# A change to a kernel

A Trainium2 kernel in raw Bass. Each change is traced through the code before it is run; then its result is given, and at the end why.

## The inputs

From the reference program:

~~~python
D_MODEL = 1024
BATCH = 1
SEQ = 256
DEPTH = 2
D_FF = 2816
FFN_RES_SCALE = 0.5
RMS_EPS = 1e-6
PLE_DIM = 256
QBLK = 128
A_HEADS = 8
A_KV_HEADS = 2
A_GROUP = A_HEADS // A_KV_HEADS
A_HEAD_DIM = 64
WINDOW = 128
B_HEADS = 8
B_Q_LORA = 256
B_KV_LORA = 128
B_NOPE_DIM = 64
B_ROPE_DIM = 32
B_V_DIM = 64
ROPE_THETA = 10000.0
C_HEADS = 16
C_HEAD_DIM = 64
FORGET_BIAS_CENTER = 3.0
N_EVEN = (DEPTH + 1) // 2
N_ODD = DEPTH // 2
EVEN_IN_SPLITS = (A_HEADS * A_HEAD_DIM, A_KV_HEADS * A_HEAD_DIM, A_KV_HEADS * A_HEAD_DIM, B_Q_LORA, B_KV_LORA, B_ROPE_DIM)
EVEN_IN_DIM = A_HEADS * A_HEAD_DIM + 2 * A_KV_HEADS * A_HEAD_DIM + B_Q_LORA + B_KV_LORA + B_ROPE_DIM
EVEN_MIX_DIM = A_HEADS * A_HEAD_DIM + B_HEADS * B_V_DIM
ODD_MIX_DIM = C_HEADS * C_HEAD_DIM
ODD_IN_DIM = 3 * ODD_MIX_DIM + C_HEADS
DEPTH_2 = 1
N_MEM = 256
EPS = 1e-6
NEG = -1e30
MOBA_HEADS = 8
MOBA_HD = 64
MOBA_WIDTH = MOBA_HEADS * MOBA_HD
MOBA_BLOCK = 256
MOBA_TOPK = 3
Q_CHUNK = 128
GMLP_GROUPS = 8
def setup_inputs(seed=0):
    out = dict(first_inputs(seed))
    for name, value in second_inputs(seed + 1).items():
        if name != "x":
            out[name + "_2"] = value
    return out
def setup_inputs(seed=0):
    import zlib
    import numpy as np
    out = dict(_drawn_inputs(seed))
    spreads = {}
    factors = {'ple_norm': 2.811,
     'ev_sinks': 3.7,
     'ev_cq_norm': 4.412,
     'ev_ckv_norm': 3.123,
     'norm_mix_g_2': 4.866,
     'gmlp_norm_g_2': 8.0,
     'norm_xa_g_2': 8.0,
     'norm_mem_g_2': 8.0,
     'norm_ffn_g_2': 30.88,
     'final_g_2': 31.968}
    for name, (base, spread) in spreads.items():
        noise = np.random.default_rng([zlib.crc32(name.encode()), seed]).standard_normal(out[name].shape)
        drawn = base * np.exp(spread * noise) if base else spread * noise
        out[name] = __import__('jax').numpy.asarray(drawn.astype(out[name].dtype))
    for name, factor in factors.items():
        out[name] = (out[name] * factor).astype(out[name].dtype)
    return out
~~~

## The kernel

This version passes the check below. Parts that the changes do not touch are left out, as marked.

~~~python
from contextlib import ExitStack
import concourse.bass as bass
from concourse import mybir
import numpy as np
F32 = mybir.dt.float32
F32R = mybir.dt.float32r
U32 = mybir.dt.uint32
BF16 = mybir.dt.bfloat16
F16 = mybir.dt.float16
ACT = mybir.ActivationFunctionType
ALU = mybir.AluOpType
AX = mybir.AxisListType.X
# ... lines 13 to 34 left out
LEAD = 2
# ... lines 36 to 110 left out
def build(nc, a, stop=None):
    with ExitStack() as ctx:
# ... lines 113 to 116 left out
        pe_done, act_done = Signal(sem("pe_done")), Signal(sem("act_done"))
        dve_done, pool_done = Signal(sem("dve_done")), Signal(sem("pool_done"))
# ... lines 119 to 144 left out
        with nc.sbuf_tensor("rounded", [P, 14336], F32R) as rounded:
            pass
        arena = sb("arena", [17408])
# ... lines 148 to 190 left out
        g0, m0 = first["gmlp"], first["xkv"]
        stored[g0:g0 + 2], stored[m0:m0 + 2] = [m0, m0 + 1], [g0, g0 + 1]
# ... lines 193 to 205 left out
        def split_hi(act, u):
            if u < N_UNITS and u not in plain:
                act.wait_ge(unit_loaded[u % RING], 16 * (u // RING + 1))
                if u >= RING:
                    act.wait_ge(*pe_done["used", u - RING])
                act.activation(w_hi[:, u % RING, :, :], raw[:, u % RING, :, :], ACT.Copy).then_inc(*act_done.mark("w_hi", u))
# ... lines 212 to 707 left out
        def tensor_turn(pe, key, src, rows, i, m, b, free=()):
# ... lines 709 to 714 left out
            last.then_inc(*pe_done.mark("turn", key, i))
        def turned_out(e, by, key, i, places, b, scale):
            e.wait_ge(*pe_done["turn", key, i])
# ... lines 718 to 1321 left out
            dve.tensor_scalar(nz, z, -1.0, None, ALU.mult).then_inc(*dve_done.mark("forget", "minus"))
            dve.wait_ge(*dve_done["forget", "minus"])
            dve.tensor_tensor(nz, z, nz, ALU.min).then_inc(*dve_done.mark("forget", "below"))
            dve.wait_ge(*dve_done["forget", "below"])
            dve.tensor_scalar(z, z, 0.0, None, ALU.min).then_inc(*dve_done.mark("forget", "low"))
            dve.wait_ge(*dve_done["forget", "low"])
            dve.wait_ge(*act_done["forget", "ln"])
            dve.tensor_tensor(lf, z, lf, ALU.subtract).then_inc(*dve_done.mark("forget", "logf"))
            split_lo(dve, o0 + 3 + LEAD)
            out_c(dve, 1, 1)
            dve.wait_ge(*pe_done["forget", 2])
            sums = shaped(bank[0][:, 0:NT * HEADS_C], NT, HEADS_C, 1)
            dve.tensor_scalar(q_in[:, :, :, DC + 1:], sums, 1.0 / SC, None, ALU.mult).then_inc(*dve_done.mark("forget", "q"))
            dve.tensor_scalar(k_in[:, :, :, DC:DC + 1], sums, -1.0, None, ALU.mult).then_inc(*dve_done.mark("forget", "k"))
            split_lo(dve, o0 + 4 + LEAD)
            split_lo(dve, o0 + 5 + LEAD)
            out_c(dve, 1, 2)
            for j in range(1, 8, 2):
                _, name, i, b, scale, dst = turn_c(0, j)
                turned_out(dve, 1, name, i, whole(dst, i, 2, WC), b, scale)
            for s in range(N_CHAIN):
                att_c[1].vector_step(dve, s - 8)
                att_c[0].vector_step(dve, s)
                if s < 6:
                    split_lo(dve, o0 + 6 + s + LEAD)
                    if s % 2:
                        out_c(dve, 1, 3 + s // 2)
                if 6 <= s < 10:
                    _, name, i, _, scale, dst = turn_c(1, s - 2)
                    turned_out(dve, 1, name, i, whole(dst, i, 2, WC), 7, scale)
                if s == N_CHAIN - 2:
                    split_lo(dve, first["od_out"] + LEAD)
            vector_project_to_h(dve, "mix1", first["od_out"], KC, hand, begun=True, ahead=1)
        def vector_project_to_h(dve, stage, u0, chunks, hand, begun=False, ahead=0):
            per = chunks // UB
            for i in range(ahead, per):
                split_lo(dve, u0 + i + LEAD)
            vector_to_h(dve, stage, 0, begun)
            for i in range(per - 1):
                split_lo(dve, u0 + per + i + LEAD)
            hand()
            vector_to_h(dve, stage, 1)
            split_lo(dve, u0 + 2 * per - 1 + LEAD)
        def pool_odd(pool):
            pool.wait_ge(*dve_done["o_lo", "B", 7])
            pool.dma_start(f_raw, a["w_f"]).then_inc(wf_loaded, 16)
            pool.dma_start(bf, a["b_f"].partition_broadcast(P)).then_inc(bf_loaded, 16)
            pool.memset(q_in[:, :, :, DC:DC + 1], 1.0 / SC)
            pool.memset(k_in[:, :, :, DC + 1:], 1.0).then_inc(*pool_done.mark("cleared", "odd"))
        qk, values_m, gates = view(0, NT, 2 * HEADS_M, DM), view(2048, NT, HEADS_M, DM), view(4096, NT, 2 * D)
        uv = view(8192, NT, 2 * G_W)
        qt_m, kt_m = (shaped(rounded[:, at:at + HEADS_M * T], HEADS_M, T) for at in (10240, 12288))
        k_low_m = shaped(rounded[:, 0:HEADS_M * T], HEADS_M, T)
        ex_m = view(14336, 3, BLK)
        wm, g_row, between_row = shaped(one_j, G_GRP, P), one_i[:, D:D + G_W], one_i[:, 0:D]
        flat_qk = qk.rearrange("p t h d -> p t (h d)")
        memory = view(10240, NT, D)
        kn, vn = view(0, NT, 512), view(1024, NT, 512)
        att_m = Attention("M", HEADS_M, up_to, lambda hd, n: qt_m[:, hd, n * P:(n + 1) * P], lambda hd: kt_m[:, hd, :],
                          lambda hd, t: values_m[:, t, hd, :], a_at(), None, ex_m, diagonal=True, more=view(3072, 2, BLK), paired=6,
                          k_low=lambda hd: k_low_m[:, hd, :])
        PAIRS_M = ((4, 5), (6, 7), (4, 5), (6, 7), (6, 7), (4, 5), (6, 7), (6, 7), (6, 7))
        def turn_m(j):
            i = 2 * (j % 2)
            if j < 2:
                return (lambda t, x: flat_qk[:, t, x * P:(x + 1) * P]), "qm", i
            return (lambda t, x: flat_qk[:, t, 512 + x * P:512 + (x + 1) * P]), "km", i
        def half_rows(half):
            return slice(half * 64, (half + 1) * 64)
        def heads_m(j, half):
            return slice(4 * (j % 2) + half, 4 * (j % 2) + 4, 2)
        def turned_m(j, half):
            return bank[j][half_rows(half), :].rearrange("p (x t) -> p x t", x=2)
        def scalar_turned_m(act, j):
            _, name, i = turn_m(j)
            act.wait_ge(*pe_done["turn", name, i])
            for half in range(2):
                dst = (qt_m, kt_m)[j // 2][half_rows(half), heads_m(j, half), :]
                last = act.activation(dst, turned_m(j, half), ACT.Copy, scale=1.0 if j // 2 else DM ** -0.5)
            last.then_inc(*act_done.mark("turned_hi", j))
        def vector_turned_m(dve, j):
            dve.wait_ge(*act_done["turned_hi", j])
            if j // 2:
                dve.wait_ge(*pe_done["turn", "km", 2])
            for half in range(2):
                heads = heads_m(j, half)
                if j // 2:
                    last = dve.tensor_tensor(k_low_m[half_rows(half), heads, :], turned_m(j, half),
                                             f32(kt_m[half_rows(half), heads, :]), ALU.subtract)
                else:
                    last = dve.scalar_tensor_tensor(qt_m[half_rows(1 - half), heads, :], turned_m(j, half), DM ** -0.5,
                                                    f32(qt_m[half_rows(half), heads, :]), ALU.mult, ALU.subtract)
            last.then_inc(*dve_done.mark("turned_lo", j))
        def pool_turned_m(pool, j):
            for dst, made in ((kt_m, act_done["turned_hi", j]), (k_low_m, dve_done["turned_lo", j])):
                pool.wait_ge(*made)
                for half in range(2):
                    last = pool.tensor_copy(dst[half_rows(1 - half), heads_m(j, half), :],
                                            f32(dst[half_rows(half), heads_m(j, half), :]))
            last.then_inc(*pool_done.mark("twice", j))
        def v_at(t):
            return uv[:, t, 512:1024]
        def mem_chunk(t, k):
            return memory[:, t, k * P:(k + 1) * P]
        def uv_chunk(t, k):
            return uv[:, t, k * P:(k + 1) * P]
        def gates_chunk(t, k):
            return gates[:, t, k * P:(k + 1) * P]
        MIX2_BANKS = (6, 7, 0, 1)
        def mix2(k):
            return gain("mix2", k)
        def tensor_moba_lift(pe, prev, part):
            wait_h(pe, prev, part)
            for i in (2 * part, 2 * part + 1):
                tensor_lift(pe, "mix2", h_chunk, 2 * i, KC, MIX2_BANKS[i])
        def scalar_moba_lift(act, part):
            if part == 0:
                act.wait_ge(*dve_done["both_gains"])
            for i in (2 * part, 2 * part + 1):
                scalar_lift(act, "mix2", 2 * i, KC, MIX2_BANKS[i], mix2, x_hi)
        def vector_moba_lift(dve, part):
            if part == 0:
                at_mix, at_first = GAINS["mix2"][0], GAINS["final"][0]
                dve.tensor_tensor(gains[:, at_mix:at_mix + KC], gains[:, at_mix:at_mix + KC], gains[:, at_first:at_first + KC],
                                  ALU.mult).then_inc(*dve_done.mark("both_gains"))
                dve.wait_ge(*dve_done["both_gains"])
            for i in (2 * part, 2 * part + 1):
                vector_lift(dve, "mix2", 2 * i, KC, MIX2_BANKS[i], mix2, x_hi, x_lo)
        MB_BANKS = ((0, 1), (4, 5))
        def spatial(b):
            both = bank[6 + b].rearrange("p (t c) -> p t c", t=NT)
            for g in range(4 * b, 4 * b + 4):
                yield g, both[:, :, g % 4 * 64:(g % 4 + 1) * 64], uv[:, :, 512 + g * 64:576 + g * 64]
        def tensor_moba(pe, prev, hand):
            m0, mo, gm, kv, o2 = (first[n] for n in ("in2", "moba", "gmlp", "xkv", "out2"))
            def unit(i):
                n, k0, u = i // 2, 4 * (i % 2), m0 + crossed(i)
                take(pe, u)
                if n >= 2 and not k0:
                    pe.wait_ge(*act_done["m", (0, 1, 3, 2, 4, 6, 7)[n - 2]])
                    if n in (2, 3, 5):
                        pe.wait_ge(*dve_done["m", (0, 1, 3, 2)[n - 2]])
                tensor_unit(pe, u, x_at(), KC, range(k0, k0 + 4), PAIRS_M[n], BLK,
                            ready=(lambda k: begin_lift(pe, "mix2", k)) if n == 0 else None,
                            between=(lambda: tensor_moba_lift(pe, prev, 1)) if i == 0 else None, name=("m", n) if k0 else None)
# ... lines 1467 to 1473 stand in the diff
            for signal, name in ((act_done, ("m", 2)), (dve_done, ("m", 2)), (dve_done, ("turned_lo", 0)), (dve_done, ("turned_lo", 2)),
                                 (pool_done, ("twice", 2))):
                pe.wait_ge(*signal[name])
            for s in range(9):
                if s == 1:
                    pe.wait_ge(*dve_done["turned_lo", 1])
                if s == 2:
                    pe.wait_ge(*dve_done["turned_lo", 3])
                    pe.wait_ge(*pool_done["twice", 3])
                if s == 5:
                    pe.wait_ge(*act_done["m", 5])
                att_m.tensor_step(pe, s)
                unit(9 + s)
            att_m.tensor_weights(pe, 7)
            att_m.tensor_values(pe, 4)
            att_m.tensor_values(pe, 5)
            def out_part(n, t, cs=range(UB)):
                for c in cs:
                    pe.wait_ge(*dve_done["o_lo", "M", UB * t + c])
                    last = product(pe, bank[MB_BANKS[n][t]][:, :], (mo + n) % RING, c, BLK, a_hi[:, c, t * P:(t + 1) * P],
                                   a_lo[:, c, t * P:(t + 1) * P], c == 0, c == UB - 1)
                if cs[-1] == UB - 1:
                    last.then_inc(*pe_done.mark("block", "ma", n, t))
            take(pe, mo)
            out_part(0, 0)
            att_m.tensor_values(pe, 6)
            att_m.tensor_values(pe, 7)
            out_part(0, 1, range(0, 2))
            take(pe, mo + 1)
            pe.wait_ge(*dve_done["o_lo", "M", 6])
            out_part(1, 0)
            out_part(0, 1, range(2, 4))
            pe_done.also("used", mo)
            out_part(1, 1)
            pe_done.also("used", mo + 1)
            pe.wait_ge(*act_done["m", 8])
            pe.wait_ge(*dve_done["v_normed", 1])
            for b in range(2):
                for g, psum, place in spatial(b):
                    last = pe.matmul(psum, wm[:, g, :], place, start=True, stop=True)
                last.then_inc(*pe_done.mark("spatial", b))
            pe.wait_ge(mem_loaded, 16)
            for i in range(4):
                if i >= 2:
                    pe.wait_ge(*act_done["z", i - 2])
                tensor_lift(pe, "mem", mem_chunk, 2 * i, KC, (2, 3, 6, 7)[i])
            def lift_uz():
                for i in range(2):
                    pe.wait_ge(*dve_done["uz", 1])
                    tensor_lift(pe, "uz", uv_chunk, 2 * i, 4, (6, 7)[i])
            def memory_half(n, u, meanwhile=None):
                for i in range(2):
                    take(pe, u + i)
                    tensor_unit(pe, u + i, x_at(), KC, range(4 * i, 4 * i + 4), ((4, 5), (0, 1))[n], BLK,
                                ready=(lambda k: begin_lift(pe, "mem", k)) if n == 0 else None, name=("mem", n) if i else None)
                    if i == 0 and meanwhile:
                        meanwhile()
            pe.wait_ge(*dve_done["weighed", "ma", 1])
            memory_half(0, gm, lift_uz)
            for n in range(2):
                take(pe, kv + n)
                if n == 1:
                    pe.wait_ge(*act_done["kv_mem", 0])
                    pe.wait_ge(*dve_done["kv_mem", 0])
                tensor_unit(pe, kv + n, a_at(), 4, range(4), MB_BANKS[n], BLK,
                            ready=(lambda k: begin_lift(pe, "uz", k)) if n == 0 else None, name=("mb", n))
            def lift_gates(part):
                pe.wait_ge(*dve_done["weighed", "mb", part])
                for i in (0, 1):
                    tensor_lift(pe, "gates", gates_chunk, 4 * part + 2 * i, KC, (6, 7, 2, 3)[2 * part + i])
            pe.wait_ge(*dve_done["weighed", "mb", 0])
            memory_half(1, kv + 2, lambda: lift_gates(0))
            for n in range(2):
                for i in range(2):
                    u = o2 + 2 * n + i
                    if n and i:
                        hand()
                    take(pe, u)
                    if i == 0 and n == 0:
                        pe.wait_ge(*dve_done["weighed", "mb", 1])
                    elif i == 0:
                        pe.wait_ge(*act_done["kv_mem", 1])
                        pe.wait_ge(*dve_done["kv_mem", 1])
                    tensor_unit(pe, u, x_at(), KC, range(4 * i, 4 * i + 4), ((4, 5), (0, 1))[n], BLK,
                                ready=(lambda k: begin_lift(pe, "gates", k)) if n == 0 else None,
                                between=(lambda: lift_gates(1)) if n == 0 and i == 0 else None,
                                name=("out2", n) if i else None)
        def out_m(e, t, n):
            e.wait_ge(*pe_done["block", "m", n, t])
            psum = bank[PAIRS_M[n][t]][:, :]
            if n < 2:
                last = scale_out(e, t, psum, flat_qk[:, t, n * BLK:(n + 1) * BLK])
            elif n == 2:
                last = values_out(e, t, psum, values_m[:, t, :, :])
            elif n < 5:
                last = e.activation(uv[:, t, (n - 3) * BLK:(n - 2) * BLK], psum, ACT.Gelu_apprx_tanh, scale=rstd(t))
            else:
                last = e.activation(gates[:, t, (n - 5) * BLK:(n - 4) * BLK], psum, ACT.Sigmoid, scale=rstd(t))
            return last
        def scalar_moba(act, prev, hand):
            m0, mo, gm, kv, o2 = (first[n] for n in ("in2", "moba", "gmlp", "xkv", "out2"))
            split_hi(act, m0 + LEAD)
            scalar_moba_lift(act, 1)
            wait_h(act, prev, 1)
            scalar_squares(act, "final1", h_tile, D, 40)
            split_hi(act, m0 + 1 + LEAD)
            act.wait_ge(*dve_done["h_normed"])
            scalar_squares(act, "mix2", h_tile, D, 0)
            split_hi(act, m0 + 2 + LEAD)
            act.wait_ge(*dve_done["rstd_both"])
            out_m(act, 0, 0).then_inc(*act_done.mark("m", 0))
            split_hi(act, m0 + 3 + LEAD)
            out_m(act, 0, 1).then_inc(*act_done.mark("m", 1))
            split_hi(act, m0 + 4 + LEAD)
            split_hi(act, m0 + 5 + LEAD)
            out_m(act, 0, 2).then_inc(*act_done.mark("m", 2))
            split_hi(act, m0 + 6 + LEAD)
            split_hi(act, m0 + 7 + LEAD)
# ... lines 1592 to 1606 stand in the diff
                        last.then_inc(*act_done.mark("m", 4 + s // 2))
            act.wait_ge(*act_done["m", 8])
            scalar_squares(act, "v", v_at, G_W, 24)
            split_hi(act, mo + LEAD)
            split_hi(act, mo + 1 + LEAD)
            for b in range(2):
                act.wait_ge(*pe_done["spatial", b])
                for g, psum, place in spatial(b):
                    last = act.activation(place, psum, ACT.Identity, bias=gains[:, GAINS["bs"][0] + g:GAINS["bs"][0] + g + 1])
                last.then_inc(*act_done.mark("z", b))
            for i in range(4):
                scalar_lift(act, "mem", 2 * i, KC, (2, 3, 6, 7)[i], lambda k: gain("mem", k), x_hi)
            act.wait_ge(*act_done["square", "v", 1])
            scalar_squares(act, "mem", lambda t: memory[:, t, :], D, 32)
            split_hi(act, gm + LEAD)
            for i in range(2):
                scalar_lift(act, "uz", 2 * i, 4, (6, 7)[i], None, a_hi)
            split_hi(act, gm + 1 + LEAD)
            act.wait_ge(*pool_done["rstd", "mem"])
            out_mem(act, 0, 0)
            for i in range(3):
                split_hi(act, kv + i + LEAD)
            for i in (0, 1):
                scalar_lift(act, "gates", 2 * i, KC, (6, 7)[i], None, x_hi)
            split_hi(act, kv + 3 + LEAD)
            out_mem(act, 0, 1)
            split_hi(act, o2 + LEAD)
            for i in (2, 3):
                scalar_lift(act, "gates", 2 * i, KC, (2, 3)[i - 2], None, x_hi)
            for i in (1, 2):
                split_hi(act, o2 + i + LEAD)
            hand()
            split_hi(act, o2 + 3 + LEAD)
        def out_mem(e, t, n):
            e.wait_ge(*pe_done["block", "mem", n, t])
            scale_out(e, t, bank[((4, 5), (0, 1))[n][t]][:, :], (kn, vn)[n][:, t, :],
                      32).then_inc(*(act_done, dve_done)[t].mark("kv_mem", n))
        def vector_moba(dve, hand):
            m0, mo, gm, kv, o2 = (first[n] for n in ("in2", "moba", "gmlp", "xkv", "out2"))
            split_lo(dve, m0 + LEAD)
            vector_moba_lift(dve, 1)
            vector_mean(dve, "final1", D, 40)
            dve.wait_ge(*pool_done["rstd", "final1"])
            dve.wait_ge(between_loaded, 16)
            for t in range(NT):
                dve.scalar_tensor_tensor(h[:, t, :], h[:, t, :], rstd(t, 40), between_row, ALU.mult,
                                         ALU.mult).then_inc(*dve_done.mark("h_normed"))
            split_lo(dve, m0 + 1 + LEAD)
            vector_mean(dve, "mix2", D, 0)
            dve.wait_ge(*pool_done["rstd", "mix2"])
            dve.tensor_tensor(small[:, 4:6], small[:, 4:6], small[:, 44:46], ALU.mult).then_inc(*dve_done.mark("rstd_both"))
            split_lo(dve, m0 + 2 + LEAD)
            dve.wait_ge(*dve_done["rstd_both"])
            out_m(dve, 1, 0).then_inc(*dve_done.mark("m", 0))
            split_lo(dve, m0 + 3 + LEAD)
            out_m(dve, 1, 1).then_inc(*dve_done.mark("m", 1))
            split_lo(dve, m0 + 4 + LEAD)
            dve.wait_ge(*act_done["m", 1])
            dve.wait_ge(*dve_done["m", 1])
            rotate(dve, "m", qk[:, :, :, 0:32], qk[:, :, :, 32:64], *trig("trig_m", DM // 2, 2 * HEADS_M),
                   shaped(arena[:, 13312:14336], NT, 16, 32), shaped(arena[:, 14336:15360], NT, 16, 32))
            split_lo(dve, m0 + 5 + LEAD)
# ... lines 1669 to 1681 stand in the diff
            dve.tensor_tensor(wm, wm, const("tri").unsqueeze(1).broadcast_to([P, G_GRP, P]),
                              ALU.mult).then_inc(*dve_done.mark("masked"))
            vector_mean(dve, "v", G_W, 24)
            dve.wait_ge(*pool_done["rstd", "v"])
            dve.wait_ge(gmlp_g_loaded, 16)
            for t in range(NT):
                dve.scalar_tensor_tensor(v_at(t), v_at(t), rstd(t, 24), g_row, ALU.mult,
                                         ALU.mult).then_inc(*dve_done.mark("v_normed", t))
            def weigh(key, first_col, n):
                for t in range(NT):
                    place = gates[:, t, first_col + n * BLK:first_col + (n + 1) * BLK]
                    dve.wait_ge(*pe_done["block", key, n, t])
                    dve.tensor_tensor(place, bank[MB_BANKS[n][t]][:, :], place,
                                      ALU.mult).then_inc(*dve_done.mark("weighed", key, n))
                    if first_col:
                        into = gates[:, t, n * BLK:(n + 1) * BLK]
                        dve.wait_ge(*dve_done["weighed", key, n])
                        dve.tensor_tensor(into, into, place, ALU.add).then_inc(*dve_done.mark("weighed", key, n))
            dve.wait_ge(*act_done["m", 8])
            for n in range(2):
                split_lo(dve, mo + n + LEAD)
                weigh("ma", 0, n)
            for i in range(4):
                vector_lift(dve, "mem", 2 * i, KC, (2, 3, 6, 7)[i], lambda k: gain("mem", k), x_hi, x_lo)
            for t in range(NT):
                dve.wait_ge(*act_done["z", 1])
                dve.tensor_tensor(uv[:, t, 0:512], uv[:, t, 0:512], v_at(t), ALU.mult).then_inc(*dve_done.mark("uz", t))
            vector_mean(dve, "mem", D, 32)
            split_lo(dve, gm + LEAD)
            for i in range(2):
                vector_lift(dve, "uz", 2 * i, 4, (6, 7)[i], None, a_hi, a_lo)
            split_lo(dve, gm + 1 + LEAD)
            dve.wait_ge(*pool_done["rstd", "mem"])
            out_mem(dve, 1, 0)
            for n in range(2):
                split_lo(dve, kv + n + LEAD)
                weigh("mb", D, n)
            split_lo(dve, kv + 2 + LEAD)
            for i in (0, 1):
                vector_lift(dve, "gates", 2 * i, KC, (6, 7)[i], None, x_hi, x_lo)
            split_lo(dve, kv + 3 + LEAD)
            out_mem(dve, 1, 1)
            split_lo(dve, o2 + LEAD)
            for i in (2, 3):
                vector_lift(dve, "gates", 2 * i, KC, (2, 3)[i - 2], None, x_hi, x_lo)
            split_lo(dve, o2 + 1 + LEAD)
            vector_to_h(dve, "out2", 0)
            split_lo(dve, o2 + 2 + LEAD)
            hand()
            vector_to_h(dve, "out2", 1)
            split_lo(dve, o2 + 3 + LEAD)
        def pool_moba(pool):
            pool.wait_ge(*dve_done["o_lo", "C1", 7])
            pool.dma_start(wm, a["gmlp_w"]).then_inc(gmlp_w_loaded, 16)
            pool.dma_start(g_row, a["gmlp_g"].partition_broadcast(P)).then_inc(gmlp_g_loaded, 16)
            pool.dma_start(between_row, a["final_norm"].partition_broadcast(P)).then_inc(between_loaded, 16)
            pool_root(pool, "final1", 40)
            pool_root(pool, "mix2", 0)
            for j in (2, 3):
                pool_turned_m(pool, j)
            pool.wait_ge(*dve_done["o_lo", "M", 7])
            pool.dma_start(memory, a["mem"].rearrange("(t p) d -> p t d", p=P)).then_inc(mem_loaded, 16)
            pool_root(pool, "v", 24)
            pool_root(pool, "mem", 32)
        kt_x, qn_x, qt_x = view(2048, HEADS_X, T), view(4096, NT, 512), view(5120, HEADS_X, T)
        att_x = Attention("X", HEADS_X, lambda n: [0, 1], lambda hd, n: qt_x[:, hd, n * P:(n + 1) * P], lambda hd: kt_x[:, hd, :],
                          lambda hd, t: vn[:, t, hd * DX:(hd + 1) * DX], a_at(), None, view(7168, 3, BLK), wide=True)
        XA_BANKS = (2, 3, 6, 7)
        def tensor_cross_start(pe, prev):
            tensor_normed(pe, "xa", prev, 0, XA_BANKS)
            for i in (0, 2):
                tensor_turn(pe, "kx", lambda t, x: kn[:, t, x * P:(x + 1) * P], P, i, 2, 6 + i // 2)
        def turn_queries(pe, t):
            pe.wait_ge(*act_done["xq", t])
            for x in range(HEADS_X):
                last = transpose_to(pe, bank[6 + t][:, x * P:(x + 1) * P], qn_x[:, t, x * P:(x + 1) * P])
            last.then_inc(*pe_done.mark("turn", "qx", t))
        def queries_turned(t):
            return qt_x[:, :, t * P:(t + 1) * P], bank[6 + t][:, :].rearrange("p (h q) -> p h q", q=P)
        def tensor_cross(pe, prev, hand):
# ... lines 1762 to 1818 left out
        def scalar_cross(act, prev, hand):
# ... lines 1820 to 1830 left out
            act.wait_ge(*pe_done["turn", "qx", 1])
# ... lines 1832 to 1847 left out
        def vector_cross(dve, hand):
            q0, xo = first["xq"], first["xo"]
            vector_normed(dve, "xa", 1, "xa", XA_BANKS)
            dve.wait_ge(*pe_done["turn", "qx", 0])
# ... lines 1852 to 2633 left out
~~~

## The check

Each version is built for the chip and then run in the instruction-level simulator with its race detector on. The run must end, and the outputs must be finite and agree with the reference within bounds. A version can fail by a data race, a semaphore race, a deadlock, NaN or inf, wrong values, a read of memory that it has not written, or a refusal by the build. The simulator fills memory that was never written with NaN and refuses most reads of bytes that still belong to an earlier tile.

## Change 1, to the kernel above

~~~diff
--- before.py
+++ after.py
@@ -1467,7 +1467,7 @@
             for i in (0, 2, 1, 3, 4, 5, 6, 7):
                 unit(i)
             pe.wait_ge(*dve_done["rotated", "m"])
-            for j in (0, 2, 1, 3):
+            for j in (2, 0, 3, 1):
                 src, name, i = turn_m(j)
                 tensor_turn(pe, name, src, P, i, 2, j)
             unit(8)
@@ -1592,15 +1592,16 @@
             for t in range(NT):
                 last = out_m(act, t, 3)
             last.then_inc(*act_done.mark("m", 3))
-            for j in (0, 2):
+            for j in (2, 0):
                 scalar_turned_m(act, j)
             split_hi(act, m0 + 8 + LEAD)
-            for j in (1, 3):
+            for j in (3, 1):
                 scalar_turned_m(act, j)
             for s in range(att_m.n_steps):
+                if s < 9:
+                    split_hi(act, m0 + 9 + s + LEAD)
                 att_m.scalar_step(act, s)
                 if s < 9:
-                    split_hi(act, m0 + 9 + s + LEAD)
                     if s % 2 == 0:
                         for t in range(NT):
                             last = out_m(act, t, 4 + s // 2)
@@ -1669,13 +1670,14 @@
             out_m(dve, 1, 2).then_inc(*dve_done.mark("m", 2))
             split_lo(dve, m0 + 6 + LEAD)
             split_lo(dve, m0 + 7 + LEAD)
-            for j in (0, 2):
+            for j in (2, 0):
                 vector_turned_m(dve, j)
             split_lo(dve, m0 + 8 + LEAD)
-            for j in (1, 3):
-                vector_turned_m(dve, j)
             for s in range(att_m.n_steps):
                 att_m.vector_step(dve, s)
+                if s == 0:
+                    for j in (1, 3):
+                        vector_turned_m(dve, j)
                 if s < 9:
                     split_lo(dve, m0 + 9 + s + LEAD)
             dve.wait_ge(gmlp_w_loaded, 16)
~~~

### Trace

1. Hunks in order.
 - Hunk 1, `tensor_moba`: the transposes are issued as j = 2, 0, 3, 1 instead of 0, 2, 1, 3. It touches `flat_qk` (read), banks 0 to 3 (written) and `pe_done["turn", ...]`.
 - Hunk 2, `scalar_moba`: `scalar_turned_m` runs 2, 0, then 3, 1, touching banks 0 to 3, `qt_m`, `kt_m` and `act_done["turned_hi", j]`. In the step loop `split_hi(act, m0 + 9 + s + LEAD)` moves ahead of `att_m.scalar_step(act, s)`.
 - Hunk 3, `vector_moba`: `vector_turned_m` runs 2, 0; then 1, 3 run after `att_m.vector_step(dve, 0)`. It touches `qt_m`, `k_low_m` and `dve_done["turned_lo", j]`.

2. The new PE order, with `turn_m` worked out.
 - j=2: name "km", i=0, columns 512 to 767 of each row block.
 - j=0: "qm", i=0, columns 0 to 255.
 - j=3: "km", i=2, columns 768 to 1023.
 - j=1: "qm", i=2, columns 256 to 511.
 
 The marks on `pe_done` therefore rise in the order (km,0), (qm,0), (km,2), (qm,2). Formerly (km,2) was the last of the four; now (qm,2) is.

3. Do the ScalarE waits still match? `scalar_turned_m` waits `act.wait_ge(*pe_done["turn", name, i])` for its own j, and reads `bank[j]`. For j=2 it waits on (km,0), the first mark. For j=0 it waits on (qm,0). Each read is preceded by its own transpose, so the reorder is harmless here. The destinations `qt_m` (rounded 10240 to 12287) and `kt_m` (12288 to 14335) are split by j into heads 0 to 3 and 4 to 7, so no two j overlap.

4. VectorE, first trip, j=2. The lines are `dve.wait_ge(*act_done["turned_hi", j])`, then `if j // 2: dve.wait_ge(*pe_done["turn", "km", 2])`, then a `tensor_tensor` into `k_low_m[half_rows(half), heads, :]`. What is the second wait for? The values read, bank 2 and `kt_m`, are already covered by `turned_hi` 2, which itself followed (km,0). So the wait on (km,2) must protect the destination.

5. Where is that destination? `k_low_m = shaped(rounded[:, 0:HEADS_M * T], HEADS_M, T)`: words 0 to 2047 of `rounded`. The tensor is opened by `with nc.sbuf_tensor("rounded", [P, 14336], F32R) as rounded: pass`, so its space is released at once, and `arena = sb("arena", [17408])` is the next allocation. The printed lines thus lay `arena` over `rounded`; the choices of offset agree with this, since `values_m` starts at 2048 and `ex_m` at 14336, where `rounded` ends. The definitions of `view` and `sb` are left out, but `qk = view(0, NT, 2 * HEADS_M, DM)` is 2*16*64 = 2048 words from 0, exactly the words of `k_low_m`.

6. Which bytes collide? For j=2, half 0 writes heads 0 and 2, words 0 to 255 and 512 to 767 on partitions 0 to 63. Half 1 writes heads 1 and 3, words 256 to 511 and 768 to 1023 on partitions 64 to 127. The transpose j=1 reads `flat_qk[:, t, x * P:(x + 1) * P]` for x = 2, 3: at t=0 these are words 256 to 511 on all 128 partitions. Head 1, words 256 to 511, partitions 64 to 127, is both written by VectorE and read by TensorE.

7. Does anything order the j=1 transposes before that write? The wait on (km,2) is met when the third transpose group completes; (qm,2) comes after it. PE completing in program order helps only earlier work, so j=0, 2 and 3 are covered and j=1 is not. `act_done["turned_hi", 2]` is the first of the four ScalarE marks and hangs on (km,0) only. The preceding `split_lo(dve, m0 + 7 + LEAD)` concerns unit m0+9, whose `w_hi` slot waits on a use RING units back; in the printed order units 0 to 7 run before the turns, and unit 8 is the first after them, so a ring deeper than one gives no such order either. The chip's engines run on their own streams and meet only through semaphores, as the Trainium skill's architecture overview states. The write after read is unordered.

8. Did the old order have that gap? There, (km,2) was the final mark, so it implied all four groups of reads of `qk`. The wait was kept by name while its meaning changed with hunk 1. The finding stands: `k_low_m` for heads 0 to 3 can overwrite queries of heads 4 to 7 still being transposed.

9. Remaining hunk 3: does moving j = 1, 3 after `vector_step(dve, 0)` deadlock? PE step 0 waits `turned_lo` 0, `turned_lo` 2 and `twice` 2. VectorE issues 2 and 0 before step 0, and Pool's `pool_turned_m(2)` needs `turned_hi` 2 and `turned_lo` 2 only. PE asks for `turned_lo` 1 at s=1 and for `turned_lo` 3 and `twice` 3 at s=2, both after step 0. The body of `vector_step` is left out; if it needs only step 0's scores, no cycle forms. VectorE's j=3 comes after step 0, and its `turned_hi` 3 is already issued by ScalarE before the loop.

10. Hunk 2's `split_hi` move: at s=0 it concerns unit m0+11 and waits on `pe_done["used", ...]` RING units back. With LEAD = 2, a ring of 3 would ask for m0+8, issued before `tensor_step(0)`, and larger rings ask for earlier units (the `crossed` order is not printed). At s=8 the same offset holds: the unit needed is issued ahead of the step concerned. No cycle appears in the printed lines.

11. Weighing. The overlap of step 6 has no ordering edge, so the race detector should meet it on any schedule, at the first `tensor_tensor` of `vector_turned_m(2)`'s half 1. Wrong queries would be only a possible consequence, depending on timing. A hang through the hidden step bodies is less likely. The forecast is a data race between TensorE's reads of `qk` for (qm,2) and VectorE's write of `k_low_m`.

Verdict before the run: it fails with a data race (chance of passing: 5 in 100).

### Result

The version failed with a data race.

~~~text
RaceCondition: Single-core race (core 0)
WRITE(rounded) without proper synchronization with prior op READ(arena) which is PE instruction #4845, but this WRITE is only synchronized with PE instructions through #4844.
Prior Instruction I-5831 :  PE Matmult out=[dt.float32@banks_set+512:[[4096, 128], [1, 128]]] in=[dt.float32@consts_sb_set:[[1362, 128], [1, 128]], dt.float32@arena_set+256:[[17408, 128], [1, 128]]] start_tensor_calc=True stop_tensor_calc=True is_transpose=True tile_size=(128, 128) tile_position=(0, 0) 
Current Instruction I-16599 : DVE TensorTensor out=[dt.float32r@rounded_set+917760:[[14336, 64], [512, 2], [1, 256]]] in=[dt.float32@banks_set+263168:[[4096, 64], [1, 512]], dt.float32@rounded_set+930048:[[14336, 64], [512, 2], [1, 256]]] op=AluOpType.subtract  update:S[dve_done]++1
~~~

## Trying a fix

Steps 6 to 8 found this. PE #4845 reads arena+256, the first transpose of (qm,2); #4844 ends (km,2). The write at rounded+917760 is partition 64, word 256 (64*14336+256), half 1 of j=2. The wait must name the new last group, (qm,2).

~~~diff
--- before.py
+++ after.py
@@ -1403,5 +1403,5 @@
             dve.wait_ge(*act_done["turned_hi", j])
             if j // 2:
-                dve.wait_ge(*pe_done["turn", "km", 2])
+                dve.wait_ge(*pe_done["turn", "qm", 2])
             for half in range(2):
                 heads = heads_m(j, half)
~~~

The mark (qm,2) follows all four transpose groups, so every read of `qk` precedes the first write of `k_low_m`; the Pool copies follow through `turned_lo`. In the printed lines TensorE issues j=1 without waiting for any `turned_lo`, so no cycle shows. No space or count changes. The remaining risk is the left-out body of `vector_step(dve, 0)`, which now precedes j=1 and 3 and would deadlock if it needed TensorE's step 1. Chance of passing: 77 in 100.

The patched version passed the check.

The run confirms that waiting on ("qm", 2) removes the race and that the moved `vector_turned_m` calls do not deadlock in the simulator; the patched version was not run on a chip. The patch cures the fault and keeps every hunk. It gives up an overlap: VectorE's j=2 may no longer start before j=1 is transposed. The forecast's doubt about `vector_step` rested on left-out lines.

## Why change 1 failed

In the passing kernel the order 0, 2, 1, 3 made ("km", 2) the last mark, so one wait covered every read of `flat_qk`; with ("qm", 2) last, that name covers three groups of four. Engines are ordered only through semaphores (the Trainium skill's architecture overview), and its tensor engine page says that matmuls complete in program order, so a wait on the last group covers all four. A chip is exposed to the same hazard; whether its timing would lose data is not run.

The trace in hindsight. The forecast of the trace was right. Steps 5 to 8 decided it and hold: the shared words of `rounded` and `arena`, the collision, the missing order, and the wait that kept its name while its meaning changed.

Step 5 rested on the left-out `sb` and `view`; the message confirms the overlay. Step 7's remark on `split_lo`, and steps 9 and 10 on `vector_step`, `scalar_step` and the ring, rested on left-out lines too. The patched version keeps the moved `vector_turned_m` calls and `split_hi`, so the doubts about a hang in steps 9 and 10 are settled for the simulator.

To carry over. When a change reorders marked groups on one engine, check each wait that stands for "all groups done" through one group's name, and confirm that this group is still last, especially where the waiter overwrites memory that the groups read under another tensor's name.
